# A change to a kernel

A Trainium2 kernel in raw Bass. Each change is traced through the code before it is run; then its result is given, and at the end why.

## The inputs

From the reference program:

~~~python
D_MODEL = 2048
BATCH = 1
SEQ = 512
DEPTH = 1
DEC_BATCH = 8
DEC_SEQ = 4
PAST_LEN = 2048
PAGE_SIZE = 128
HEAD_DIM = 128
MIX_WIDTH = D_MODEL
ATT_WIDTH = MIX_WIDTH // 2
N_ATT_HEADS = ATT_WIDTH // HEAD_DIM
SGU_WIDTH = MIX_WIDTH - ATT_WIDTH
N_SGU_GROUPS = SGU_WIDTH // HEAD_DIM
CHUNK = 128
BRANCHES = ((128, 1), (512, 4), (2048, 16))
ATT_WINDOW = max(w for w, _ in BRANCHES)
BAND = 128
N_KEYS = 128
N_EXPERTS = N_KEYS * N_KEYS
PEER_HEADS = 8
PEER_TOPK = 16
D_QUERY = 256
D_QHALF = D_QUERY // 2
TOK_BLOCK = 128
EPS = 1e-6
IN_SPLITS = (ATT_WIDTH, 2 * ATT_WIDTH, 3 * ATT_WIDTH, 3 * ATT_WIDTH + SGU_WIDTH)
IN_WIDTH = 3 * ATT_WIDTH + 2 * SGU_WIDTH
kernel_name = 'hybrid_dilated_sgu_peer_step'
_drawn_inputs = setup_inputs
def setup_inputs(seed: int = 0) -> dict:
    key = jax.random.key(seed)
    ks = jax.random.split(key, 24)
    f32 = jnp.float32
    def nrm(k, shape, s=1.0):
        return s * jax.random.normal(k, shape, dtype=f32)
    buf = min(ATT_WINDOW, PAST_LEN)
    return {
        'x_prompt': nrm(ks[0], (BATCH, SEQ, D_MODEL)),
        'x_sample': nrm(ks[1], (DEC_BATCH, DEC_SEQ, D_MODEL)),
        'cache_k': nrm(ks[2], (DEPTH, DEC_BATCH, buf, N_ATT_HEADS, HEAD_DIM)),
        'cache_v': nrm(ks[3], (DEPTH, DEC_BATCH, buf, N_ATT_HEADS, HEAD_DIM)),
        'c_prompt': nrm(ks[4], (BATCH, D_MODEL)),
        'c_sample': nrm(ks[5], (DEC_BATCH, D_MODEL)),
        'w_ada': nrm(ks[6], (DEPTH, D_MODEL, 6 * D_MODEL), 0.5 * D_MODEL ** -0.5),
        'b_ada': nrm(ks[7], (DEPTH, 6 * D_MODEL), 0.01),
        'g_norm1': 1.0 + nrm(ks[8], (DEPTH, D_MODEL), 0.02),
        'w_in': nrm(ks[9], (DEPTH, D_MODEL, IN_WIDTH), D_MODEL ** -0.5),
        'ln_v_g': 1.0 + nrm(ks[10], (DEPTH, SGU_WIDTH), 0.02),
        'ln_v_b': nrm(ks[11], (DEPTH, SGU_WIDTH), 0.01),
        'w_spatial': nrm(ks[12], (DEPTH, N_SGU_GROUPS, CHUNK, CHUNK), CHUNK ** -0.5),
        'b_spatial': 1.0 + nrm(ks[13], (DEPTH, N_SGU_GROUPS, CHUNK), 0.02),
        'w_out': nrm(ks[14], (DEPTH, MIX_WIDTH, D_MODEL), MIX_WIDTH ** -0.5),
        'g_norm2': 1.0 + nrm(ks[15], (DEPTH, D_MODEL), 0.02),
        'w_query': nrm(ks[16], (DEPTH, D_MODEL, PEER_HEADS * D_QUERY), D_MODEL ** -0.5),
        'sub_keys': nrm(ks[17], (DEPTH, 2, N_KEYS, D_QHALF), D_QHALF ** -0.5),
        'expert_u': nrm(ks[18], (DEPTH, N_EXPERTS, D_MODEL), D_MODEL ** -0.5),
        'expert_v': nrm(ks[19], (DEPTH, N_EXPERTS, D_MODEL), 0.5),
        'g_final': 1.0 + nrm(ks[20], (D_MODEL,), 0.02),
    }
def setup_inputs(seed=0):
    import zlib
    import numpy as np
    out = dict(_drawn_inputs(seed))
    spreads = {}
    factors = {'b_ada': 3.785,
     'ln_v_g': 2.941,
     'ln_v_b': 5.659,
     'b_spatial': 8.0,
     'g_norm2': 4.566,
     'g_final': 2.86}
    for name, (base, spread) in spreads.items():
        noise = np.random.default_rng([zlib.crc32(name.encode()), seed]).standard_normal(out[name].shape)
        drawn = base * np.exp(spread * noise) if base else spread * noise
        out[name] = jnp.asarray(drawn.astype(out[name].dtype))
    for name, factor in factors.items():
        out[name] = (out[name] * factor).astype(out[name].dtype)
    return out
~~~

## The kernel

This version passes the check below. Parts that the changes do not touch are left out, as marked.

~~~python
import math
from contextlib import ExitStack
import concourse.bass as bass
from concourse import mybir
F32 = mybir.dt.float32
I32 = mybir.dt.int32
U32 = mybir.dt.uint32
ALU = mybir.AluOpType
ACT = mybir.ActivationFunctionType
AX_X = mybir.AxisListType.X
P = 128
D = 2048
KD = D // P
SEQ, NB_P = 512, 4
DECB, DECT = 8, 4
NS = DECB * DECT
BLOCKS = 5
SB = NB_P
ROWS = [P] * NB_P + [NS]
H, DH = 8, 128
AW = H * DH
G = 8
# ... lines 23 to 27 left out
NKEY = 128
PH = 8
TOPK = 16
SLOTS = PH * TOPK
NC = 512
IN_T = (3 * AW + 2 * AW) // NC
OUT_T = D // NC
# ... lines 35 to 38 left out
QUAD = 32
# ... lines 40 to 84 left out
CT0 = TK0 + 1264
WS0 = CT0 + 3 * P
ACC0 = WS0 + G * P + G * NS
# ... lines 88 to 96 left out
DENSE = 3
GATHERED = DENSE * SLOTS
# ... lines 99 to 113 stand in the diff
    order = [(0, i, early) for i in range(EARLY_TILES)]
    order += [(0, i, everyone) for i in range(EARLY_TILES, NKEY)]
    order += [(0, i, range(DENSE - 1, DENSE)) for i in range(EARLY_TILES)]
    return order + [(1, i, everyone) for i in range(NKEY)]
TILES = dense_order()
N_LOW = NKEY + EARLY_TILES
CHUNK_AT = [m for m in range(len(TILES)) if TILES[m][1] % JS == 0]
CHUNK_OF = [sum(1 for a in CHUNK_AT if a <= m) - 1 for m in range(len(TILES))]
assert EARLY_TILES % JS == 0
FIRST_TILE = {(h, b): min(m for m, t in enumerate(TILES) if t[0] == h and b in t[2]) for h in range(2) for b in range(DENSE)}
# ... lines 124 to 132 left out
    return t_qa(p, 3) + 0.6 + 0.5 * i
T_NORM1 = 9.0
# ... lines 135 to 141 stand in the diff
T_ATT = t_in(IN_T - 1, 3) + 7.0
def t_att(h):
    return T_ATT + 3.75 * h
# ... lines 145 to 151 stand in the diff
def t_out(n, q):
    return T_OUT + 1.8 * (4 * n + q)
T_NORM2 = t_out(OUT_T - 1, 3) + 2.2
T_QB = T_NORM2 + 8.5
# ... lines 156 to 161 left out
def t_top(b, h, piece):
# ... lines 163 to 167 left out
        return TOP_2[h] + 0.7 * piece
    if b == 3:
# ... lines 170 to 183 stand in the diff
VALUE_AT = {}
OWN = []
# ... lines 186 to 192 left out
class Side:
    def __init__(self, *programs):
        self.due = [(next(p), i, p) for i, p in enumerate(programs)]
    def upto(self, t):
        while self.due and min(d[:2] for d in self.due)[0] <= t:
            t0, i, p = min(self.due, key=lambda d: d[:2])
            self.due.remove((t0, i, p))
            for nxt in p:
                assert nxt >= t0
                self.due.append((nxt, i, p))
                break
NORM_ROWS = [P] * 4 + [P, P, NS] * 2
GATE_COL = {(b, h): (b * PH + h) % 8 for b in range(BLOCKS) for h in range(PH)}
def trunk_step(nc, x_prompt, x_sample, cache_k, cache_v, c_prompt, c_sample, w_ada, b_ada, g_norm1, w_in,
# ... lines 207 to 209 left out
    with ctx:
        arena = ctx.enter_context(nc.sbuf_tensor("arena", [P, WORDS], F32))
        ps = ctx.enter_context(nc.psum_tensor("ps", [P, 8, NC], F32))
        mod_dram = nc.dram_tensor("modulation", (1 + DECB, 6 * D), F32, kind="Internal").ap()
        x1_dram = nc.dram_tensor("x_mid", (SEQ + NS, D), F32, kind="Internal").ap()
        c_dram = nc.dram_tensor("dense_coefs", (CHUNKS, P, TGS, GRP_T * JS), F32, kind="Internal").ap()
        def sem(name):
            return ctx.enter_context(nc.semaphore(name))
        def sems(name, n):
            return [sem(f"{name}{i}") for i in range(n)]
        def at(offset, *shape, rows=P):
            n = math.prod(shape)
            assert offset + n <= WORDS
            v = arena[0:rows, offset:offset + n]
            if len(shape) == 2:
                v = v.rearrange("p (a b) -> p a b", b=shape[1])
            if len(shape) == 3:
                v = v.rearrange("p (a b c) -> p a b c", b=shape[1], c=shape[2])
            return v
# ... lines 229 to 262 left out
        iota_key = const(NKEY)
        iota16 = iota_key[:, 0:TOPK]
        iota_i = at(TK0 + KD * QUAD, NKEY).bitcast(I32)
        act_sum = const(2, GRP)
        act_gelu = const(2, GRP)
        mod_t = const(2, KD, 1 + DECB)
        ws_t, wd_t = at(WS0, G, P), at(WS0 + G * P, G, NS, rows=NS)
        idx_all = at(IDX0, BLOCKS, SLOTS).bitcast(I32)
# ... lines 271 to 281 stand in the diff
        acc = at(WS0, D)
        h2 = [at(H20, D), at(H20 + D, D)] + [at(Z0 + D * i, D) for i in range(3)]
# ... lines 284 to 308 left out
        ws_in, wd_in = at(F0, G, P), at(F0 + G * P, G, NS, rows=NS)
        sub_in = at(F0 + G * P + G * NS, 2, NKEY)
        mod_row = [at(off, NC) for off in (MIX0 + 2 * D, HB0 + 2 * D, ACC0, ACC0 + NC)]
# ... lines 312 to 359 left out
        def heads_of(b, h):
            return PH * b + h
# ... lines 362 to 370 stand in the diff
        ww_loaded, ww_used = sems("ww_loaded", W_RING), sem("ww_used")
        quarter_full, quarter_copied = sem("quarter_full"), sem("quarter_copied")
        turn_full, turn_free = sems("turn_full", 3), sems("turn_free", 3)
# ... lines 374 to 397 left out
        u_loaded, v_loaded = sems("u_loaded", RING), sems("v_loaded", RING)
        def value_home(t):
            of_u, n = VALUE_AT[t]
            return (u_slot if of_u else v_slot)[n % RING], (u_loaded if of_u else v_loaded)[n % RING], 16 * (n // RING + 1)
# ... lines 402 to 410 stand in the diff
        y_stored = sem("y_stored")
        pieces = {}
# ... lines 413 to 441 left out
        def _(pe):
            TT, MM = nc.tensor.transpose, nc.tensor.matmul
            def turn_many(key, sources):
                bank = take_turn(pe, key)
                at_col = 0
# ... lines 447 to 649 left out
            def turns_b(name, nth, src, t0):
                for b in range(2, BLOCKS):
                    yield t0 + b - 2
                    if b == 2 and name == "hb":
                        pe.wait_ge(qry_copied, 2 * PH - 2)
                        pe.wait_ge(sca_copied, 4 * (PH - 2))
                    pe.wait_ge(norm_h, nth + b - 2 + 1)
                    for g in range(4):
                        turn_many((name, b, g), [(src[b - 2][0:ROWS[b], (4 * g + k) * P:(4 * g + k + 1) * P], ROWS[b], P) for k in range(4)])
# ... lines 659 to 684 left out
            def mix_b():
                for i in range(2):
                    for b in range(2, BLOCKS):
                        yield t_mix(i, b)
                        pe.wait_ge(ln_done, b + 1)
                        r = ROWS[b]
                        bank = take_turn(pe, ("m", b, i))
                        for g in range(4):
                            w = ws_t if b < NB_P else wd_t
                            ins = MM(ps[0:r, bank, g * P:(g + 1) * P], w[0:r, 4 * i + g, 0:r],
                                     z1[0:r, b - 2, (4 * i + g) * P:(4 * i + g + 1) * P], start=True, stop=True)
                        turned(ins, ("m", b, i))
                    for b in range(2, BLOCKS):
                        yield t_mix(i, b) + 2.0
                        wait_turn_taken(pe, ("m", b, i))
                        turn_many(("mt", b, i), [(z2[0:ROWS[b], b - 2, (4 * i + g) * P:(4 * i + g + 1) * P], ROWS[b], P) for g in range(4)])
            def attention_b():
# ... lines 702 to 799 left out
            def project_out():
                for n in range(OUT_T):
                    for q in range(4):
                        yield t_out(n, q)
                        if n + q == 0:
                            wait_turn_taken(pe, ("ot", DECB - 1))
                            pe.wait_ge(ss_free, DECB)
                        w = w_quarter(W_OUT + 4 * n + q)
                        project_quarter(mix_tb, w, q, outb_free, 2 * n, IN_T + n)
                    yield t_out(n, 3) + 1.2
                    fold(("of", n), IN_T + n + 1)
            def query_b():
                for p in range(PH // 2):
                    for q in range(4):
                        yield t_qb(p, q)
                        if p + q == 0:
                            wait_norm_turned(pe, [("h2b", b, g) for b in range(2, BLOCKS) for g in range(4)])
# ... lines 817 to 819 left out
                    for i in range(2):
# ... lines 821 to 825 left out
                        for j in range(2):
                            for b in range(2, BLOCKS):
                                ins = MM(ps[0:ROWS[b], 6 + j, (b - 2) * NKEY:(b - 1) * NKEY], qry_b[j][:, cols_b(b)], sub_t[:, j, :],
                                         start=True, stop=True)
                        ins.then_inc(scb_full, 1)
            def build_dense():
                for b in range(DENSE):
                    yield C_FROM[b] + 0.4
                    pe.wait_ge(coef_done, SLOTS // GRP * (b + 1))
                    pe.wait_ge(keys_split, b + 1)
                    if b:
                        pe.wait_ge(quad_taken, QUADS * b)
# ... lines 838 to 865 stand in the diff
                    yield t_tile(m)
                    if m == 0:
                        pe.wait_ge(quad_taken, QUADS * (DENSE - 1))
                        pe.wait_ge(scb_copied, 6 * PH)
                        pe.wait_ge(qry_copied, 4 * PH - 2)
                    if m == EARLY_TILES:
                        pe.wait_ge(quad_taken, QUADS * DENSE)
                    tile_loaded(m)
                    for b in TILES[m][2]:
                        ins = tile_of_block(m, b)
                    ins.then_inc(tile_used, 1)
                yield t_tile(N_LOW)
                for b in range(DENSE):
                    if b:
                        pe.wait_ge(low_free, 2 * b)
                    for m in range(N_LOW, N_LOW + V_DENSE):
                        tile_loaded(m)
                        ins = tile_of_block(m, b)
                        if b == DENSE - 1:
                            ins.then_inc(tile_used, 1)
                for m in range(N_LOW + V_DENSE, len(TILES)):
# ... lines 887 to 889 left out
                    ins.then_inc(tile_used, 1)
            side = Side(query_a(), turns_b("hb", 4, x_b, T_TURN1), project_in(), mix_b(), attention_b(), sample_keys(),
# ... lines 892 to 897 left out
            pe.wait_ge(fin_sq[1], 2)
            for i in range(2):
                if i:
                    pe.wait_ge(fin_x[1], 2)
# ... lines 902 to 905 left out
        def _(act):
            A = nc.scalar
            act.wait_ge(in_c, 32)
            A.activation(c_in, c_in, ACT.Silu).then_inc(silu_done, 1)
# ... lines 910 to 915 left out
            def sqrt_of(u):
                act.wait_ge(norm_ms, u + 1)
                s = stat[0:NORM_ROWS[u], u:u + 1]
                A.activation(s, s, ACT.Sqrt).then_inc(norm_rt, 1)
            def sqrt_ln(b):
                act.wait_ge(ln_var, b + 1)
                s = stat[0:ROWS[b], 10 + b:11 + b]
                A.activation(s, s, ACT.Sqrt).then_inc(ln_rt, 1)
            act.wait_ge(pool_const, 10)
            take(("c",), c_t[:, :, 0:1 + DECB], (KD, 1 + DECB))
            def in_a(i):
# ... lines 927 to 940 left out
                for b in range(2):
                    A.activation(dst[:, b, half * NC:(half + 1) * NC], ps[:, banks[b], :],
                                 ACT.Gelu if name in "gu" else ACT.Copy).then_inc(in_free, 1)
# ... lines 944 to 1045 left out
            def gates():
                for b in range(BLOCKS):
                    for h in range(PH):
                        if b + h:
                            yield t_top(b, h, 4)
                            gate(b, h)
# ... lines 1052 to 1059 left out
            def turns_b(name, dst, t0):
                for b in range(2, BLOCKS):
                    yield t0 + b - 2 + 0.1
                    if b == 2 and name == "hb":
                        act.wait_ge(idx_ready, heads_of(0, PH - 2))
                    for g in range(4):
                        if name == "hb" and b < NB_P:
                            bank = wait_turn_full(act, (name, b, g))
                            for k in range(4):
                                shift, scale = (mod_t[:, part, 4 * g + k, 0:1] for part in range(2))
                                ins = A.activation(dst[:, 4 * g + k, cols_b(b)], ps[:, bank, k * P:(k + 1) * P], ACT.Identity, bias=shift, scale=scale)
                            turn_taken(ins, (name, b, g))
                        else:
                            take((name, b, g), dst[:, 4 * g:4 * g + 4, cols_b(b)], (4, ROWS[b]))
# ... lines 1074 to 1103 left out
            def mix_b():
                yield T_LN + 5.0
                act.wait_ge(ln_done, BLOCKS)
                act.dma_start(sgp, z1[0:NS, 2, :]).then_inc(sgu_stored, 16)
                act.wait_ge(idx_ready, heads_of(0, PH))
                for i in range(2):
                    for b in range(2, BLOCKS):
                        yield t_mix(i, b) + 2.1
                        take(("mt", b, i), mix_tb[:, H + 4 * i:H + 4 * i + 4, cols_b(b)], (4, ROWS[b]))
            def attention_b():
                for h in range(H):
# ... lines 1115 to 1130 left out
                    A.copy(mix_tb[:, h, 0:2 * P], ps[:, 4, 0:2 * P]).then_inc(o_free, 1)
            def sample_keys():
# ... lines 1133 to 1135 left out
                for n in range(H * DECB):
# ... lines 1137 to 1142 left out
                    if n % H >= 4:
                        A.copy(key_t[n % 2][:, :, width:width + NS], k_st[:, 2 * pair:2 * pair + 2, :]).then_inc(keys_new, 1)
                    for i in range(2):
                        take(("kt", n, i), key_t[n % 2][:, i, 0:width], (width,))
            def sample_values():
                for b in range(DECB):
                    yield t_soft(b) + 0.8
                    act.wait_ge(s_biased, b + 1)
                    A.activation(prob_s, prob_s, ACT.Exp, bias=stat[:, 60:61], accum_out=stat[:, 61:62]).then_inc(s_exped, 1)
# ... lines 1152 to 1156 left out
                    A.copy(prob_st[0:NS, CH, :], ps[0:NS, bank, (CH - 4) * P:(CH - 3) * P]).then_inc(new_turned, 1)
# ... lines 1158 to 1162 left out
                    A.copy(att_s, ps[:, 4, 0:2 * P].rearrange("p (g n) -> p g n", n=P)).then_inc(os_free, 1)
# ... lines 1164 to 1170 left out
            def project_out():
                for n in range(OUT_T):
                    yield t_out(n, 3) + 1.1
                    act.wait_ge(quarter_full, IN_T + n + 1)
                    if n:
                        wait_turn_full(act, ("of", n - 1))
                    A.copy(partial, ps[:, 4, :]).then_inc(quarter_copied, 1)
            def query_b():
                for p in range(PH // 2):
                    for i in range(2):
# ... lines 1181 to 1187 left out
                        for j in range(2):
                            A.copy(qry_b[j], ps[:, 2 + 2 * i + j, 0:NB_COLS]).then_inc(qry_copied, 1)
# ... lines 1190 to 1193 left out
            def scores_b(h):
                act.wait_ge(scb_full, h + 1)
                for j in range(2):
                    for b in range(2, BLOCKS):
                        r = ROWS[b]
                        A.copy(sc_sb[b][0:r, h, j, :], ps[0:r, 6 + j, (b - 2) * NKEY:(b - 1) * NKEY]).then_inc(scb_copied, 1)
            def gelus(n):
# ... lines 1201 to 1203 left out
                A.activation(act_gelu[:, n % 2, :], act_sum[:, n % 2, :], ACT.Gelu).then_inc(gelu_done, 1)
            def build_dense():
                for b in range(DENSE):
# ... lines 1207 to 1219 stand in the diff
                            wait_tile(act, ("out", OUT_T - 1))
                        A.copy(stage[part % 2].rearrange("p c t j -> p t c j")[:, at_t:at_t + 4, :, :],
                               ps[:, n % 2, :].rearrange("p (t c j) -> p t c j", t=4, j=JS)).then_inc(quad_taken, 1)
                        if n % 8 == 7:
                            act.wait_ge(quad_taken, n + 1)
                            act.dma_start(c_dram[:, :, part, :].rearrange("c p x -> p c x"),
                                          stage[part % 2].rearrange("p c t j -> p c (t j)")).then_inc(stage_stored[part % 2], 16)
            def reload():
# ... lines 1228 to 1237 left out
                act.dma_start(gate2_kept, mod_dram[0, 5 * D:6 * D].partition_broadcast(P)).then_inc(kept_loaded, 16)
# ... lines 1239 to 1246 left out
                act.dma_start(gate2_kept_s, bass.AP(row.tensor, row.offset, [[6 * D, DECB], [0, DECT], [1, D]])).then_inc(kept_s_loaded, 16)
            def halves(b):
                return [slice(HALF * i, HALF * i + HALF) for i in range(2)]
            def square(b, i, junk):
                c = (66 + b, (90, 91)[b == SB])[i] if b >= DENSE else 66 + b
                cols = halves(b)[i] if b >= DENSE else slice(0, D)
                A.activation(junk, h2[b][0:ROWS[b], cols], ACT.Square, accum_out=stat[0:ROWS[b], c:c + 1]).then_inc(fin_sq[b // DENSE], 1)
            def root(b):
                act.wait_ge(fin_ms[b // DENSE], b % DENSE + 1)
                s1 = stat[0:ROWS[b], 66 + b:67 + b]
                A.activation(s1, s1, ACT.Sqrt).then_inc(fin_rt[b // DENSE], 1)
            def store(b):
                for i, cols in enumerate(halves(b) if b == SB else (slice(0, D),)):
                    act.wait_ge(fin_y[b // DENSE], b % DENSE + 1 + i)
                    act.dma_start(y_of[b][:, cols], h2[b][0:ROWS[b], cols]).then_inc(y_stored, 16)
            def finish(b, s):
# ... lines 1263 to 1267 left out
                if after == LAG + 3:
                    if b == SB:
                        A.activation(stat[0:NS, 95:96], stat[0:NS, 0:1], ACT.Sqrt)
                    else:
                        act.wait_ge(low_free, 2 * DENSE)
                    for i in range(2):
                        act.wait_ge(fin_x[1], 2 + i if b == SB else 1)
                        if b < SB and i:
                            act.wait_ge(fin_sq[1], 1)
                        square(b, i, v_slot[i][0:NS, 0:HALF] if b == SB else ps[:, 0:2, :].rearrange("p a n -> p (a n)"))
                if after == LAG + 4:
# ... lines 1279 to 1302 stand in the diff
            act.wait_ge(kb_stored, 48)
            act.wait_ge(sgu_stored, 16)
        @block.vector
        def _(dv):
# ... lines 1307 to 1541 left out
            def choose(b, h):
# ... lines 1543 to 1574 left out
                wide = [ROWS[b], TOPK, TOPK]
# ... lines 1576 to 1616 left out
            def choices():
                for b in range(BLOCKS):
                    for h in range(PH):
                        if b + h:
                            yield t_top(b, h, 0)
                            scores_ready(b, h)
                            for piece, _ in enumerate(choose(b, h)):
                                yield t_top(b, h, piece + 1)
            def gates():
                for b in range(BLOCKS):
                    for h in range(PH):
                        if b + h:
                            yield t_top(b, h, 5)
                            gate_end(b, h)
            def norm1_b():
# ... lines 1632 to 1646 left out
            def mix_b():
# ... lines 1648 to 1665 left out
            def attention_b():
# ... lines 1667 to 1692 left out
            def mask_queries(b):
                m = q_mask[b % 2]
                own = bass.AP(m.tensor, m.offset, [m.ap[0], [NS + DECT, H], [1, DECT]])
                V.tensor_copy(own, q_st[:, :, DECT * b:DECT * b + DECT]).then_inc(q_masked, 1)
            def sample_scores():
# ... lines 1698 to 1732 left out
            def project_out():
# ... lines 1734 to 1761 left out
                for i in range(3):
                    yield T_NORM2 + 4.0 + i
# ... lines 1764 to 1766 left out
                    modulate(7 + i, x_b[i], x_b[i], *((scale2_bp, shift2_bp) if i < 2 else (scale2_bs, shift2_bs)))
            def build_dense():
# ... lines 1769 to 1794 stand in the diff
                dv.wait_ge(gelu_done, n + 1)
                if b < NB_P:
                    dv.wait_ge(gate_done, heads_of(b, j // TOPK + 1))
                V.tensor_tensor(gates[:, j:j + GRP], act_gelu[:, n % 2, :], gates[:, j:j + GRP], ALU.mult).then_inc(coef_done, 1)
            def add(t):
                b, j = STREAM[t]
                scale = (gate_all[:, b, :] if b < NB_P else gate_rep)[:, j:j + 1]
                dv.wait_ge(coef_done, t // GRP + 1)
# ... lines 1803 to 1809 stand in the diff
                    dv.wait_ge(fin_x[1], 1)
                if j == 0:
                    V.tensor_scalar(acc, value, scale, None, ALU.mult).then_inc(add_done, 1)
                else:
                    V.scalar_tensor_tensor(out=acc, in0=value, scalar=scale, in1=acc, op0=ALU.mult, op1=ALU.add).then_inc(add_done, 1)
            def end_half(half, b):
                for c in range(2):
                    cols = slice(half * HALF + c * NC, half * HALF + (c + 1) * NC)
                    sums = ps[:, BANK[half, b] + c, :]
                    link(V.tensor_tensor(sums, sums, gate2_kept[:, cols], ALU.mult))
                    ins = V.tensor_tensor(h2[b][:, cols], h2[b][:, cols], sums, ALU.add)
                    if half == 0:
                        ins.then_inc(low_free, 1)
                    else:
                        ins.then_inc(fin_x[0], 1)
            def end_low():
                yield T_LOW
                dv.wait_ge(tile_used, N_LOW)
                dv.wait_ge(x1_back, 48)
                dv.wait_ge(kept_loaded, 32)
                for b in range(DENSE):
                    end_half(0, b)
            def mean(b):
                ms = stat[0:ROWS[b], 66 + b:67 + b]
                dv.wait_ge(fin_sq[b // DENSE], b + 1 if b < DENSE else 2 * (b - DENSE + 1))
                if b >= DENSE:
                    other = 91 if b == SB else 90
                    link(V.tensor_tensor(ms, ms, stat[0:ROWS[b], other:other + 1], ALU.add))
                V.tensor_scalar(ms, ms, 1.0 / D, EPS, ALU.mult, ALU.add).then_inc(fin_ms[b // DENSE], 1)
            def scale_rows(b):
                r, ms = ROWS[b], stat[0:ROWS[b], 66 + b:67 + b]
                dv.wait_ge(fin_rt[b // DENSE], b % DENSE + 1)
                link(V.reciprocal(ms, ms))
                for cols in (slice(0, HALF), slice(HALF, D)) if b == SB else (slice(0, D),):
                    V.scalar_tensor_tensor(out=h2[b][0:r, cols], in0=h2[b][0:r, cols], scalar=ms, in1=gfin_kept[0:r, cols],
                                           op0=ALU.mult, op1=ALU.mult).then_inc(fin_y[b // DENSE], 1)
            def finish(b, s):
                after = s - FINAL[b]
                if after == LAG + 1:
                    dv.wait_ge(add_done, FINAL[b] + 1 - GATHERED)
                    dv.wait_ge(fin_loaded[b - DENSE], 16)
                    if b == SB:
                        dv.wait_ge(kept_s_loaded, 16)
                        sums = ps[0:NS, 0:2, :].rearrange("p a n -> p (a n)")
                        for i in range(2):
# ... lines 1855 to 1857 left out
                            V.tensor_tensor(h2[b][0:NS, cols], h2[b][0:NS, cols], sums, ALU.add).then_inc(fin_x[1], 1)
                    else:
                        dv.wait_ge(kept_loaded, 32)
                        link(V.tensor_tensor(acc, acc, gate2_kept, ALU.mult))
                        V.tensor_tensor(h2[b], h2[b], acc, ALU.add).then_inc(fin_x[1], 1)
                if after == LAG + 4:
# ... lines 1864 to 1870 stand in the diff
                    b, j = STREAM[s]
                    n, k = s // GRP, s % GRP
# ... lines 1873 to 1880 left out
                    V.tensor_tensor_reduce(out=u_slot[s % RING], in0=u_slot[s % RING], in1=h2[b], scale=1.0, scalar=0.0,
# ... lines 1882 to 1884 left out
                for b in range(DENSE, BLOCKS):
                    finish(b, s)
# ... lines 1887 to 1899 stand in the diff
                if u >= R_RING:
                    sp.wait_ge(wr_used, u - R_RING + 1)
# ... lines 1902 to 1908 left out
            def load_mod(part, dst_p, dst_s, s_p, s_s):
                cols = slice(part * D, (part + 1) * D)
                if dst_p is not None:
                    sp.dma_start(dst_p, mod_dram[0, cols].partition_broadcast(P)).then_inc(s_p, 16)
                if dst_s is not None:
                    row = mod_dram[1, cols]
                    sp.dma_start(dst_s[0:NS, :], bass.AP(row.tensor, row.offset, [[6 * D, DECB], [0, DECT], [1, D]])).then_inc(s_s, 16)
            def load_in_b(i, q):
                load_w(W_IN + 4 * i + q, quarter(w_in_v, COL0[IN_B[i][0]] + int(IN_B[i][1]), q))
            sp.dma_start(c_in[0:1, :], c_prompt).then_inc(in_c, 16)
            sp.dma_start(c_in[1:1 + DECB, :], c_sample).then_inc(in_c, 16)
# ... lines 1920 to 1988 left out
            wait_turn_full(sp, ("kt", H * DECB - 1, 1))
            load_w(W_OUT, quarter(w_out_v, 0, 0))
            load_mod(2, gate1_bp, gate1_bs, x1b_loaded, x1b_loaded)
            sp.wait_ge(ss_full, H * DECB)
            load_x(1)
            sp.wait_ge(os_full, 2 * DECB - 1)
            for u in range(1, 3):
                load_w(W_OUT + u, quarter(w_out_v, u // 4, u % 4))
            wait_turn_full(sp, ("ot", DECB - 1))
# ... lines 1998 to 2010 left out
            for i, b in enumerate((2, 3, SB)):
# ... lines 2012 to 2017 left out
                load_w(W_QB + u, quarter(w_query_v, u // 4, u % 4))
            sp.wait_ge(ww_used, W_QB + 16)
# ... lines 2020 to 2044 stand in the diff
            def step(ins):
                steps[0] += 1
# ... lines 2047 to 2051 left out
            def spread(row, *dims):
                return bass.AP(row.tensor, row.offset, [*dims, [0, QUAD], [1, NC]])
            def load_bada(n):
                if n < 2:
                    for part in range(2):
                        rows = slice(2 * QUAD * part, 2 * QUAD * (part + 1))
                        pool.dma_start(mod_row[n][rows, :], spread(b_ada[0, part * D + n * 2 * NC:], [NC, 2])).then_inc(bada_loaded[n], 16)
# ... lines 2059 to 2068 stand in the diff
            for c in range(2):
                step(nc.gpsimd.iota(tmp_i[1][:, (NEAR + c) * P:(NEAR + c + 1) * P].rearrange("p (m r) -> p m r", r=2).bitcast(I32),
                                    pattern=[[-16, 64], [-2, 2]], base=PAST - c, channel_multiplier=0))
            step(nc.gpsimd.iota(tmp_i[1][:, (CH - 1) * P:NK].rearrange("p (m r) -> p m r", r=4).bitcast(I32),
                                pattern=[[-16, 32], [-1, 4]], base=PAST - 1024, channel_multiplier=0))
            step(nc.gpsimd.iota(tmp_i[1][:, NK:NKS].rearrange("p (b t) -> p b t", t=DECT).bitcast(I32),
                                pattern=[[0, DECB], [-1, DECT]], base=0, channel_multiplier=0))
            step(nc.gpsimd.memset(c_t, 0.0))
            step(nc.gpsimd.iota(iota_i, pattern=[[1, NKEY]], base=0, channel_multiplier=0))
            step(nc.gpsimd.iota(slope_s.bitcast(I32), pattern=[[0, 1]], base=0, channel_multiplier=1))
# ... lines 2079 to 2088 stand in the diff
                pool.dma_start(g1_rows[n][2 * QUAD:P, :], spread(g_norm1[0, n * 2 * NC:], [NC, 2])).then_inc(in_g1, 16)
            pool.dma_start(g2_rows, spread(g_norm2[0, :], [NC, 4])).then_inc(in_g2, 16)
            step(nc.gpsimd.memset(bias_new, 0.0))
            v = bias_new.rearrange("p b (k t) -> p b k t", t=DECT)
            step(nc.gpsimd.affine_select(out=v, in_=v, compare_op=ALU.is_equal, fill=NEG, base=0,
                                         pattern=[[1, DECB], [-1, DECB], [0, DECT]], channel_multiplier=0))
            pool.dma_start(bs_p, b_spatial[0].rearrange("g t -> t g"), allow_slow_non_contiguous=True).then_inc(in_misc, 16)
            for b in range(DECB):
                r = slice(DECT * b, DECT * b + DECT)
                pool.dma_start(bs_s[r, :], b_spatial[0, :, 0:DECT].rearrange("g t -> t g"), allow_slow_non_contiguous=True).then_inc(in_misc, 16)
            pool.dma_start(ln_g_a, ln_v_g[0].partition_broadcast(P)).then_inc(in_misc, 16)
            pool.dma_start(ln_b_a, ln_v_b[0].partition_broadcast(P)).then_inc(in_misc, 16)
            for n in range(2):
                wait_turn_full(pool, ("mr", n))
                load_bada(4 + n)
            for n in range(2, GROUPS):
# ... lines 2105 to 2113 stand in the diff
                pool.dma_start(x1_a[b], x_of[b]).then_inc(x1a_loaded, 16)
            pool.wait_ge(ln_done, 2)
            pool.dma_start(gate1_a, mod_dram[0, 2 * D:3 * D].partition_broadcast(P)).then_inc(x1a_loaded, 16)
            pool.wait_ge(o_full, H)
            pool.dma_start(shift2_a, mod_dram[0, 3 * D:4 * D].partition_broadcast(P)).then_inc(mod2a_loaded, 16)
# ... lines 2119 to 2129 left out
            for s in range(END + LAG):
# ... lines 2131 to 2144 left out
                if t >= GATHERED:
                    of_u, n = VALUE_AT[t]
                    if t == GATHERED:
                        for i in range(2):
                            pool.wait_ge(stage_stored[i], 16 * TGS // 2)
# ... lines 2150 to 2153 left out
                    value, loaded, _ = value_home(t)
# ... lines 2155 to 2175 left out
~~~

## The check

Each version is built for the chip and then run in the instruction-level simulator with its race detector on. The run must end, and the outputs must be finite and agree with the reference within bounds. A version can fail by a data race, a semaphore race, a deadlock, NaN or inf, wrong values, a read of memory that it has not written, or a refusal by the build. The simulator fills memory that was never written with NaN and refuses most reads of bytes that still belong to an earlier tile.

## Change 1, to the kernel above

~~~diff
--- before.py
+++ after.py
@@ -99,15 +99,15 @@
 HALF = D // 2
 GRP_T = 32
 TGS = DENSE * P // GRP_T
-JS = 8
+JS = 4
 CHUNKS = NKEY // JS
-V_DENSE = 4
-EARLY_TILES = 40
-PAIRS = P // 2
+V_DENSE = 6
+C_RING = 3
+EARLY_TILES = 64
 QUADS = P // 4
 STAGE0 = R0 + RING * D
 CB0 = HB0
-VD0 = CB0 + 2 * TGS * JS * GRP_T
+VD0 = CB0 + C_RING * TGS * JS * GRP_T
 assert VD0 + V_DENSE * HALF <= Z0
 def dense_order():
     everyone, early = range(DENSE), range(DENSE - 1)
@@ -135,7 +135,7 @@
 T_TURN1 = 30.0
 T_IN = 33.8
 def t_in(i, q):
-    return T_IN + 1.8 * (4 * i + q)
+    return T_IN + 2.4 * (4 * i + q)
 T_LN = t_in(5, 3) + 2.5
 def t_mix(half, b):
     return t_in(6 + half, 3) + 2.0 + 0.4 * (b - 2)
@@ -145,7 +145,7 @@
 T_S = t_att(H - 1) + 6.0
 def t_key(n):
     h = n % H
-    return T_S + 2.0 + 6.6 * (n // H) + (0.6 * h if h < 4 else 4.5 + 0.6 * (h - 4))
+    return T_S + 2.0 + 3.6 * (n // H) + (0.4 * h if h < 4 else 2.0 + 0.4 * (h - 4))
 def t_soft(b):
     return t_key(H * (b + 1)) + 0.3
 T_OUT = t_soft(DECB - 1) + 5.0
@@ -170,14 +170,15 @@
         return 330 + 12.0 * h + 2 * piece
     return 440 + 7.0 * h + piece
 C_FROM = [131.0, 258.0, 385.5]
-C_STEP = [1.8, 0.75, 0.27]
-def t_pair(b, g):
-    return C_FROM[b] + 1.0 + C_STEP[b] * g
+C_STEP = [3.6, 0.9, 0.4]
+def t_quad(b, q):
+    return C_FROM[b] + 1.0 + C_STEP[b] * q
 def t_tile(m):
     if m < EARLY_TILES:
-        return t_pair(1, PAIRS) + 3.0 + (t_pair(2, PAIRS) - t_pair(1, PAIRS) - 4.0) * m / EARLY_TILES
-    return t_pair(2, PAIRS) + 2.0
-T_LOW = 470
+        return t_quad(1, QUADS) + 3.0 + (C_FROM[2] - t_quad(1, QUADS) - 4.0) * m / EARLY_TILES
+    return t_quad(2, QUADS) + 2.0
+T_LOW = 474
+T_HIGH = 534
 T_X1 = 402
 T_KEPT = 434
 T_SAMPLE = 499
@@ -271,11 +272,11 @@
         gate_all = at(IDX0 + BLOCKS * SLOTS, BLOCKS, SLOTS)
         idx_rep = at(IDX0 + 2 * BLOCKS * SLOTS, NS).bitcast(I32)
         gate_rep = at(IDX0 + 2 * BLOCKS * SLOTS + NS, NS)
-        slot_keys, slot_t = at(ACC0 + 4 * P, 2, P), at(CT0, 3, P)
-        one_hot = [at(ACC0 + 4 * P * i, 2, 2, P) for i in range(2)]
-        keys_int = at(ACC0, 2, P).bitcast(I32)
+        slot_keys, slot_t = at(WS0 + 8 * P, 2, P), at(CT0, 3, P)
+        one_hot = [at(WS0 + 8 * P * i, 2, 4 * P) for i in range(2)]
+        keys_int = at(WS0, 2, P).bitcast(I32)
         stage = [at(STAGE0 + P * GRP_T * i, CHUNKS, GRP_T, JS) for i in range(2)]
-        dense_c = [at(CB0 + TGS * JS * GRP_T * i, DENSE * P, JS) for i in range(2)]
+        dense_c = [at(CB0 + TGS * JS * GRP_T * i, DENSE * P, JS) for i in range(C_RING)]
         dense_v = [at(VD0 + HALF * i, HALF) for i in range(V_DENSE)]
         u_slot = [at(R0 + D * i, D) for i in range(RING)]
         v_slot = [at(R0 + D * (RING + i), D) for i in range(RING)]
@@ -362,9 +363,9 @@
         def cols_b(b):
             return slice((b - 2) * P, (b - 2) * P + ROWS[b])
         pool_const, tables_done = sem("pool_const"), sem("tables_done")
-        in_c, in_g1, in_g2, in_ws, in_wd, in_sub, in_misc = (sem(n) for n in ("in_c", "in_g1", "in_g2", "in_ws", "in_wd", "in_sub", "in_misc"))
+        in_c, in_g1, in_g2, in_spatial, in_sub, in_misc = (sem(n) for n in ("in_c", "in_g1", "in_g2", "in_spatial", "in_sub", "in_misc"))
         xa_loaded = sems("xa_loaded", 2)
-        bada_loaded, mod_stored = sems("bada_loaded", 4), sems("mod_stored", 4)
+        bada_loaded, mod_stored = sems("bada_loaded", 4), sem("mod_stored")
         silu_done, tri_done = sem("silu_done"), sem("tri_done")
         mod_ready, quarter_ready = sem("mod_ready"), sem("quarter_ready")
         wr_loaded, wr_used = sems("wr_loaded", R_RING), sem("wr_used")
@@ -402,9 +403,9 @@
         pool_go, u_done, add_done = sem("pool_go"), sem("u_done"), sem("add_done")
         gelu_done, coef_done = sem("gelu_done"), sem("coef_done")
         keys_split, slots_turned, slot_t_done = sem("keys_split"), sem("slots_turned"), sem("slot_t_done")
-        hot_ready, hot_used, quad_taken = sem("hot_ready"), sem("hot_used"), sem("quad_taken")
+        hot_ready, hot_scaled, hot_used, quad_taken = (sem(n) for n in ("hot_ready", "hot_scaled", "hot_used", "quad_taken"))
         stage_stored = sems("stage_stored", 2)
-        c_loaded, dv_loaded, tile_used = sems("c_loaded", 2), sems("dv_loaded", V_DENSE), sem("tile_used")
+        c_loaded, dv_loaded, tile_used = sems("c_loaded", C_RING), sems("dv_loaded", V_DENSE), sem("tile_used")
         x1_back, kept_s_loaded, low_free = sem("x1_back"), sem("kept_s_loaded"), sem("low_free")
         fin_loaded, acc_folded = sems("fin_loaded", 2), sem("acc_folded")
         fin_x, fin_sq, fin_ms, fin_rt, fin_y = (sems(n, 2) for n in ("fin_x", "fin_sq", "fin_ms", "fin_rt", "fin_y"))
@@ -838,28 +839,26 @@
                     for i, src in enumerate((gate_all[:, b, :], slot_keys[:, 0, :], slot_keys[:, 1, :])):
                         ins = TT(ps[:, 0, i * P:(i + 1) * P], src, ident)
                     ins.then_inc(slots_turned, 1)
-                    for g in range(PAIRS):
-                        yield t_pair(b, g) + 0.2
-                        n = PAIRS * b + g
-                        quad = n // 2
-                        pe.wait_ge(hot_ready, n + 1)
-                        if g % 2 == 0 and quad >= 2:
-                            pe.wait_ge(quad_taken, quad - 1)
-                        for i in range(2):
-                            at_col = (2 * (g % 2) + i) * P
-                            ins = MM(ps[:, quad % 2, at_col:at_col + P], one_hot[n % 2][:, i, 1, :], one_hot[n % 2][:, i, 0, :],
-                                     start=True, stop=True, skip_group_check=True)
+                    for q in range(QUADS):
+                        yield t_quad(b, q) + 0.4 * C_STEP[b]
+                        n = QUADS * b + q
+                        pe.wait_ge(hot_scaled, 4 * (n + 1))
+                        if n >= 2:
+                            pe.wait_ge(quad_taken, n - 1)
+                        for i in range(4):
+                            ins = MM(ps[:, n % 2, i * P:(i + 1) * P], one_hot[n % 2][:, 1, i * P:(i + 1) * P],
+                                     one_hot[n % 2][:, 0, i * P:(i + 1) * P], start=True, stop=True, skip_group_check=True)
                         ins.then_inc(hot_used, 1)
             def tile_of_block(m, b):
                 half, i, _ = TILES[m]
-                weights = dense_c[CHUNK_OF[m] % 2][:, P * b:P * b + P, i % JS]
+                weights = dense_c[CHUNK_OF[m] % C_RING][:, P * b:P * b + P, i % JS]
                 for c in range(2):
                     ins = MM(ps[:, BANK[half, b] + c, :], weights, dense_v[m % V_DENSE][:, c * NC:(c + 1) * NC],
                              start=(m == FIRST_TILE[half, b]), stop=(m == LAST_TILE[half, b]), skip_group_check=True)
                 return ins
             def tile_loaded(m):
                 u = CHUNK_OF[m]
-                pe.wait_ge(c_loaded[u % 2], 16 * (u // 2 + 1))
+                pe.wait_ge(c_loaded[u % C_RING], 16 * (u // C_RING + 1))
                 pe.wait_ge(dv_loaded[m % V_DENSE], 16 * (m // V_DENSE + 1))
             def dense():
                 for m in range(N_LOW):
@@ -1207,13 +1206,25 @@
                     yield C_FROM[b] + 0.5
                     act.wait_ge(slots_turned, b + 1)
                     if b:
-                        act.wait_ge(hot_ready, PAIRS * b)
+                        act.wait_ge(hot_ready, QUADS * b)
+                        act.wait_ge(hot_scaled, 4 * QUADS * b)
                     A.copy(slot_t, ps[:, 0, 0:3 * P].rearrange("p (i t) -> p i t", t=P)).then_inc(slot_t_done, 1)
-                    for q in range(QUADS):
-                        yield t_pair(b, 2 * q + 1) + 0.4
-                        n = QUADS * b + q
+                    for q in range(QUADS + 1):
+                        if q < QUADS:
+                            yield t_quad(b, q) + 0.2 * C_STEP[b]
+                            n = QUADS * b + q
+                            act.wait_ge(hot_ready, n + 1)
+                            if q == 0:
+                                act.wait_ge(slot_t_done, b + 1)
+                            for i in range(4):
+                                hot = one_hot[n % 2][:, 0, i * P:(i + 1) * P]
+                                A.activation(hot, hot, ACT.Copy, scale=slot_t[:, 0, 4 * q + i:4 * q + i + 1]).then_inc(hot_scaled, 1)
+                        if q == 0:
+                            continue
+                        yield t_quad(b, q) + 0.3 * C_STEP[b]
+                        n = QUADS * b + q - 1
                         part, at_t = n // 8, 4 * (n % 8)
-                        act.wait_ge(hot_used, 2 * n + 2)
+                        act.wait_ge(hot_used, n + 1)
                         if n % 8 == 0 and part >= 2:
                             act.wait_ge(stage_stored[part % 2], 16 * (part // 2))
                         if n == 0:
@@ -1279,24 +1290,28 @@
                     root(b)
                 if after == LAG + 6:
                     store(b)
+            def end_high():
+                for b in range(DENSE):
+                    yield T_HIGH + b + 0.5
+                    act.wait_ge(fin_x[0], 2 * (b + 1))
+                    if b >= 2:
+                        act.wait_ge(fin_sq[0], b - 1)
+                    square(b, 0, at(VD0 + D * (b % 2), D))
+                yield T_HIGH + 4.0
+                for b in range(DENSE):
+                    root(b)
+                yield T_HIGH + 6.0
+                for b in range(DENSE):
+                    store(b)
             side = Side(query_a(), gates(), sqrts(4, T_NORM1 + 0.2), turns_b("hb", h_tb, T_TURN1), project_in(), sqrts_ln(), mix_b(),
                         attention_b(), sample_keys(), sample_values(), project_out(), sqrts(7, T_NORM2 + 1.1),
-                        turns_b("h2b", h2_tb, T_NORM2 + 4.5), query_b(), build_dense(), reload())
+                        turns_b("h2b", h2_tb, T_NORM2 + 4.5), query_b(), build_dense(), reload(), end_high())
             for s in range(END + LAG + 8):
                 if s % GRP == GRP - 1 and s < END:
                     gelus(s // GRP)
                 for b in range(DENSE, BLOCKS):
                     finish(b, s)
                 side.upto(s)
-            for b in range(DENSE):
-                act.wait_ge(fin_x[0], 2 * (b + 1))
-                if b >= 2:
-                    act.wait_ge(fin_sq[0], b - 1)
-                square(b, 0, at(VD0 + D * (b % 2), D))
-            for b in range(DENSE):
-                root(b)
-            for b in range(DENSE):
-                store(b)
             act.wait_ge(y_stored, 16 * (BLOCKS + 1))
             act.wait_ge(kva_stored, 64)
             act.wait_ge(vb_stored, 48)
@@ -1769,26 +1784,24 @@
                 for b in range(DENSE):
                     yield C_FROM[b]
                     if b:
-                        dv.wait_ge(hot_used, PAIRS * b)
+                        dv.wait_ge(hot_used, QUADS * b)
                         dv.wait_ge(slots_turned, b)
                     dv.wait_ge(idx_ready, heads_of(b, PH))
                     first = mark(V.tensor_scalar(keys_int[:, 0, :], idx_all[:, b, :], 7, None, ALU.logical_shift_right))
                     link(V.tensor_scalar(keys_int[:, 1, :], idx_all[:, b, :], NKEY - 1, None, ALU.bitwise_and))
                     V.tensor_copy(slot_keys, keys_int).then_inc(keys_split, 1)
-                    for g in range(PAIRS):
-                        yield t_pair(b, g)
-                        n = PAIRS * b + g
-                        if g == 0:
+                    for q in range(QUADS):
+                        yield t_quad(b, q)
+                        n = QUADS * b + q
+                        if q == 0:
                             dv.wait_ge(slot_t_done, b + 1)
                             dv.wait_ge(keys_split, b + 1)
                         if n >= 2:
                             dv.wait_ge(hot_used, n - 1)
-                        for i in range(2):
-                            t = 2 * g + i
-                            V.tensor_scalar(one_hot[n % 2][:, i, 0, :], iota_key, slot_t[:, 1, t:t + 1], slot_t[:, 0, t:t + 1],
-                                            ALU.is_equal, ALU.mult)
-                            ins = V.tensor_scalar(one_hot[n % 2][:, i, 1, :], iota_key, slot_t[:, 2, t:t + 1], None, ALU.is_equal)
-                        ins.then_inc(hot_ready, 1)
+                        wide = [P, 2, 4, P]
+                        V.tensor_tensor(one_hot[n % 2].rearrange("p i (t n) -> p i t n", n=P),
+                                        iota_key.unsqueeze(1).unsqueeze(1).broadcast_to(wide),
+                                        slot_t[:, 1:3, 4 * q:4 * q + 4].unsqueeze(3).broadcast_to(wide), ALU.is_equal).then_inc(hot_ready, 1)
             def coefs(n):
                 b, j = STREAM[n * GRP]
                 gates = gate_all[:, b, :] if b < NB_P else gate_rep
@@ -1803,7 +1816,7 @@
                 value, loaded, n_loaded = value_home(t)
                 dv.wait_ge(loaded, n_loaded)
                 if t == GATHERED:
-                    dv.wait_ge(hot_used, PAIRS * DENSE)
+                    dv.wait_ge(hot_used, QUADS * DENSE)
                 else:
                     dv.wait_ge(add_done, t - GATHERED)
                 if j == 0 and b == SB:
@@ -1864,7 +1877,19 @@
                     mean(b)
                 if after == LAG + 5:
                     scale_rows(b)
-            side = Side(choices(), gates(), norm1_b(), mix_b(), attention_b(), sample_scores(), project_out(), build_dense(), end_low())
+            def end_high():
+                for b in range(DENSE):
+                    yield T_HIGH + b
+                    if b == 0:
+                        dv.wait_ge(tile_used, len(TILES))
+                    end_half(1, b)
+                yield T_HIGH + 3.5
+                for b in range(DENSE):
+                    mean(b)
+                yield T_HIGH + 5.0
+                for b in range(DENSE):
+                    scale_rows(b)
+            side = Side(choices(), gates(), norm1_b(), mix_b(), attention_b(), sample_scores(), project_out(), build_dense(), end_low(), end_high())
             dv.wait_ge(norm_h, 4)
             for s in range(END + LAG + 8):
                 if s < END:
@@ -1887,13 +1912,6 @@
                 if GATHERED <= s - LAG < END:
                     add(s - LAG)
                 side.upto(s)
-            dv.wait_ge(tile_used, len(TILES))
-            for b in range(DENSE):
-                end_half(1, b)
-            for b in range(DENSE):
-                mean(b)
-            for b in range(DENSE):
-                scale_rows(b)
         @block.sync
         def _(sp):
             def load_r(u, src):
@@ -2020,25 +2038,25 @@
             def load_chunk(u):
                 half, i, blocks = TILES[CHUNK_AT[u]]
                 parts = slice(4 * blocks[0], 4 * blocks[-1] + 4)
-                if u >= 2:
-                    sp.wait_ge(tile_used, CHUNK_AT[u - 1])
+                if u >= C_RING:
+                    sp.wait_ge(tile_used, CHUNK_AT[u - C_RING + 1])
                 for n in range(2):
                     sp.wait_ge(stage_stored[n], 8 * 4 * (blocks[-1] + 1))
-                sp.dma_start(dense_c[u % 2][:, GRP_T * parts.start:GRP_T * parts.stop, :].rearrange("p t j -> p (t j)"),
-                             c_dram[i // JS, :, parts, :].rearrange("p g x -> p (g x)")).then_inc(c_loaded[u % 2], 16)
+                sp.dma_start(dense_c[u % C_RING][:, GRP_T * parts.start:GRP_T * parts.stop, :].rearrange("p t j -> p (t j)"),
+                             c_dram[i // JS, :, parts, :].rearrange("p g x -> p (g x)")).then_inc(c_loaded[u % C_RING], 16)
             def load_tile(m):
                 half, i, _ = TILES[m]
                 if m >= V_DENSE:
                     sp.wait_ge(tile_used, m - V_DENSE + 1)
                 sp.dma_start(dense_v[m % V_DENSE], v_rows[i * NKEY:(i + 1) * NKEY, half * HALF:(half + 1) * HALF]).then_inc(dv_loaded[m % V_DENSE], 16)
-            load_chunk(0)
-            for m in range(len(TILES)):
-                load_tile(m)
-                u = CHUNK_OF[m]
-                if m == CHUNK_AT[u] + V_DENSE and u + 1 < len(CHUNK_AT) and CHUNK_AT[u + 1] != EARLY_TILES:
-                    load_chunk(u + 1)
-                if EARLY_TILES and m == EARLY_TILES + V_DENSE - 1:
-                    load_chunk(u)
+            loads = [(CHUNK_AT[max(u - C_RING + 1, 0)] + V_DENSE - 1 if m < EARLY_TILES else
+                      max(CHUNK_AT[max(u - C_RING + 1, 0)], EARLY_TILES) + V_DENSE - 1, 0, u) for u, m in enumerate(CHUNK_AT)]
+            loads += [(m, 1, m) for m in range(len(TILES))]
+            for _, of_tile, i in sorted(loads):
+                if of_tile:
+                    load_tile(i)
+                else:
+                    load_chunk(i)
         @block.gpsimd
         def _(pool):
             steps = [0]
@@ -2059,10 +2077,10 @@
                 else:
                     pool.dma_start(mod_row[n % 4], spread(b_ada[0, n * D:], [NC, 4])).then_inc(bada_loaded[n % 4], 16)
             step(nc.gpsimd.memset(wd_in, 0.0))
-            pool.dma_start(ws_in, w_spatial[0].rearrange("g t s -> t g s")).then_inc(in_ws, 16)
+            pool.dma_start(ws_in, w_spatial[0].rearrange("g t s -> t g s")).then_inc(in_spatial, 16)
             for b in range(DECB):
                 r = slice(DECT * b, DECT * b + DECT)
-                pool.dma_start(wd_in[r, :, r], w_spatial[0, :, 0:DECT, 0:DECT].rearrange("g t s -> t g s")).then_inc(in_wd, 16)
+                pool.dma_start(wd_in[r, :, r], w_spatial[0, :, 0:DECT, 0:DECT].rearrange("g t s -> t g s")).then_inc(in_spatial, 16)
             step(nc.gpsimd.iota(tmp_i[0][:, 0:SEQ].bitcast(I32), pattern=[[-1, SEQ]], base=SEQ - P, channel_multiplier=1))
             step(nc.gpsimd.iota(tmp_i[1][:, 0:NEAR * P].rearrange("p (c r) -> p c r", c=NEAR).bitcast(I32),
                                 pattern=[[-1, NEAR], [-NEAR, P]], base=NEAR * P, channel_multiplier=0))
@@ -2079,10 +2097,9 @@
             pool.dma_start(sub_in, sub_keys[0].rearrange("j n c -> n j c")).then_inc(in_sub, 16)
             for n in range(4):
                 load_bada(n)
-            pool.wait_ge(in_ws, 16)
+            pool.wait_ge(in_spatial, 16 * (1 + DECB))
             nc.gpsimd.affine_select(out=ws_in, in_=ws_in, compare_op=ALU.is_ge, fill=0.0, base=0,
                                     pattern=[[0, G], [-1, P]], channel_multiplier=1).then_inc(tri_done, 1)
-            pool.wait_ge(in_wd, 16 * DECB)
             nc.gpsimd.affine_select(out=wd_in, in_=wd_in, compare_op=ALU.is_ge, fill=0.0, base=0,
                                     pattern=[[0, G], [-1, NS]], channel_multiplier=1).then_inc(tri_done, 1)
             for n in range(2):
@@ -2105,9 +2122,8 @@
                 pool.wait_ge(mod_ready, n + 1)
                 for t in range(4):
                     cols = slice(n * D + t * NC, n * D + (t + 1) * NC)
-                    pool.dma_start(mod_dram[:, cols], mod_row[n % 4][QUAD * t:QUAD * t + 1 + DECB, :]).then_inc(mod_stored[n - 2], 16)
-            for i in range(4):
-                pool.wait_ge(mod_stored[i], 64)
+                    pool.dma_start(mod_dram[:, cols], mod_row[n % 4][QUAD * t:QUAD * t + 1 + DECB, :]).then_inc(mod_stored, 16)
+            pool.wait_ge(mod_stored, 64 * 4)
             pool.dma_start(scale2_a, mod_dram[0, 4 * D:5 * D].partition_broadcast(P)).then_inc(mod2a_loaded, 16)
             wait_tile(pool, ("in", IN_T - 1))
             for b in range(2):
~~~

### Trace

1. The diff in order.
   - JS 8 to 4, V_DENSE 4 to 6, new C_RING 3, EARLY_TILES 40 to 64; VD0 moves.
   - t_in, t_key, C_STEP and t_tile are re-timed; t_quad replaces t_pair; T_HIGH is added.
   - one_hot, slot_keys and keys_int move from ACC0 to WS0; dense_c gets three slots.
   - in_ws and in_wd merge; mod_stored becomes one semaphore; hot_scaled is added.
   - PE takes quads of four tokens (banks 0 and 1) and uses the C_RING index.
   - ACT scales the one-hots, then takes quads; end_high joins the sides of ACT and DVE.
   - DVE builds eight one-hots with one tensor_tensor; counts become QUADS.
   - SP sorts chunk and tile loads by key.
   - Pool waits on the merged semaphores.

2. Sizes. One dense_c slot is 384*4 = 1536 words, three are 4608. Six dense_v slots are 6144 words, so the end is CB0 + 10752, against 10240 before. `assert VD0 + V_DENSE * HALF <= Z0` guards it; Z0 and some of the waits before SP's first dense load are left out. Stage stays 32*32*4 = 4096 words = `P * GRP_T`. A quad copy is 4*32*4 = 512 words, one bank, with three free dims. The c_dram row is 32*4 = 128 words, and both store and load read it as (t, j). Consistent.

3. Does WS0 still hold live data? one_hot spans WS0 to WS0+2048, over ws_t and wd_t (1280 words) and part of mod_row[2] and [3], which the old one_hot also covered. `MM(... w[0:r, 4*i+g, 0:r] ...)` reads ws_t or wd_t last at t_mix(1, 4) = 33.8+2.4*31+2.0+0.8 = 111.0. DVE first overwrites at C_FROM[0] = 131. The mix output z2 is transposed by PE after `wait_turn_taken(pe, ("m", b, i))`; the consumer's body is among the left-out lines. If DVE is that consumer, it has already waited for those matmuls. No printed line puts another reader in WS0 then.

4. Overlays inside one_hot. keys_int is in slot 0, slot_keys in slot 1. Quad 0 overwrites keys_int after `keys_split`; quad 1 overwrites slot_keys after `slot_t_done`, which ACT gives after `slots_turned`. For b=1 DVE waits `hot_used` 32 before writing keys_int. PE gives hot_used only after hot_scaled, so the ACT accesses are covered too.

5. The new DVE operand: output `[P,2,4,128]`, iota with two zero steps, `slot_t[:, 1:3, 4q:4q+4]` with step 0 last. That is three free dims, and the Trainium skill gives this layout three 3-D patterns, with partitions counted apart. Index i=0 compares row 1 (high key), i=1 row 2 (low key), as before. Both inputs start in partition 0, so the quadrant hazard does not arise.

6. The scaling: `A.activation(hot, hot, ACT.Copy, scale=slot_t[:, 0, 4*q+i:...])` multiplies only the i=0 half, which was the gated half before. Scale may be a per-partition pointer according to the Trainium skill. Is slot_t ready for ACT itself? `if q == 0: act.wait_ge(slot_t_done, b + 1)` covers it. Is slot_t overwritten early at b=1? ACT waits hot_ready 32 (DVE's read) and hot_scaled 128 (its own).

7. Ring counts. PE n=0 waits hot_scaled 4; n=2 waits quad_taken 1 and writes bank 0, whose quad 0 is taken; n=95 waits 384 and quad_taken 94. Bank 0 also holds the slot transposes; PE's hot_scaled wait comes after ACT's own slot_t_done. DVE n=2 waits hot_used 1. ACT takes quad q-1 at `hot_used >= n+1` after scaling q. Scaling quad q needs only DVE, and DVE needs quad q-2 used, so no cycle forms. The last pass q=32 takes quad 31; its `continue` applies only to q=0. Yields rise: block 0 ends at 132+3.6*32.3 = 248.3, before 258.5; block 2 at 386.5+12.9 = 399.4.

8. Loads. TILES holds 64+64+64+128 = 320 and N_LOW is 192. Chunks 0, 1, 2 carry key 5, issued before tile 5; none waits on tiles. Chunk 3 has key 9 and waits tile_used 4. Slot 0 then holds chunk 0, whose tiles are 0 to 3. At the boundary, chunks 16, 17, 18 have key 69 and wait 56, 60, 64. Tiles 64 to 68 before them wait 59 to 63. All of these are reached by early tiles alone, and PE's tile 64 needs only chunk 16.

9. The resident pass: PE needs tiles 192 to 197 and chunks 48, 49 before tile_used passes 192. Chunk 49 has key 193, wait 188; chunk 50 has key 197, before tile 197, and waits tile_used CHUNK_AT[48] = 192. Tile 197 waits 192. Both are met. Tile 198 waits 193, after the b=2 pass. Does anything between need more? Chunk 51 has key 201. None does.

10. Stage waits: four parts per block, two per stage, so 32 per block; the load waits 64 and 96. Block 2's stores come only after a wait on the prior total of their stage, so 64 is not met by mixed increments.

11. Merged semaphores. in_spatial receives 1+8 DMAs and the wait is 144, the full total. mod_stored receives 4 groups times 4 DMAs = 256, waited in full. The intermediate-value hazard does not apply.

12. end_high. END = 384+128+32 = 544 is inferred, so T_HIGH+6 = 540 is reached. DVE ends halves at 534 to 536, ACT squares at 534.5 to 536.5, DVE means at 537.5, ACT roots at 538, DVE scales at 539, ACT stores at 540: each producer precedes its consumer. The DVE wait for tile_used 320 needs low_free from T_LOW 474. Junk for b=2 waits fin_sq[0] 1. kept_loaded and x1_back were waited in end_low.

13. Re-timing of the sample keys: t_soft(b)+0.8 now lands at 1.1 into the next batch, between key heads 2 and 3 rather than in the gap before head 4. Whether the turn banks tolerate that interleaving rests on left-out bodies; the keyed waits (`take`, `wait_turn_full`) follow recorded counts, and no printed line shows a cycle.

14. Forecast. No printed line fails. The riskiest new access is the one_hot region shared by DVE, ACT and PE; `pe.wait_ge(hot_scaled, 4 * (n + 1))` with `dv.wait_ge(hot_used, n - 1)` closes it. The remaining risk is a deadlock from the re-timed interleaving, or a race in the left-out layout. A pass is expected.

Verdict before the run: it passes the check (chance of passing: 72 in 100).

### Result

The version passed the check. It also gave the right result on a Trainium2 chip.

## Why change 1 passed

A near version deadlocked:

~~~text
DeadlockException: Deadlock detected!
simulate(): machine quiescent with 21 timeline(s) still parked — deadlock:
  Core 0: SP waits for ACT, ACT waits for PE, PE waits for SP.
  Core 0: SP is stuck at I-15828 (EventSemaphore, just before kernel.py:2045): stage_stored0 (Sem226) is 64 and must be >= 96. ACT I-9384 (DMACopy, kernel.py:1236) would add 16, but comes 48 instructions after I-9318, where ACT is stuck; 1 more instruction would add to it.
  Core 0: ACT is stuck at I-9318 (EventSemaphore, just before kernel.py:1211): slots_turned (Sem220) is 2 and must be >= 3. PE I-5457 (Matmult, kernel.py:840) would add 1, but comes 17 instructions after I-5436, where PE is stuck.
[cut]
~~~

From that version to this one:

~~~diff
--- before.py
+++ after.py
@@ -2050,5 +2050,6 @@
                     sp.wait_ge(tile_used, m - V_DENSE + 1)
                 sp.dma_start(dense_v[m % V_DENSE], v_rows[i * NKEY:(i + 1) * NKEY, half * HALF:(half + 1) * HALF]).then_inc(dv_loaded[m % V_DENSE], 16)
-            loads = [(CHUNK_AT[max(u - C_RING + 1, 0)] + V_DENSE - 1, 0, u) for u in range(len(CHUNK_AT))]
+            loads = [(CHUNK_AT[max(u - C_RING + 1, 0)] + V_DENSE - 1 if m < EARLY_TILES else
+                      max(CHUNK_AT[max(u - C_RING + 1, 0)], EARLY_TILES) + V_DENSE - 1, 0, u) for u, m in enumerate(CHUNK_AT)]
             loads += [(m, 1, m) for m in range(len(TILES))]
             for _, of_tile, i in sorted(loads):
~~~

The tightest place is SP's load order at the early boundary. Chunk 16 starts at tile 64 and carries all three blocks, so `load_chunk` waits for `stage_stored` 8*4*3 = 96, which exists only after ACT has stored block 2. PE builds block 2 only after early tiles 0 to 63, because its printed schedule (`t_tile`) puts them before `C_FROM[2]`.

In the near version chunk 16 has key CHUNK_AT[14]+5 = 61 and sorts before tile 61. SP parks there with tiles 61 to 63 not issued. The message shows SP at `stage_stored0` 64, needing 96; ACT at `slots_turned` 2, needing 3; and PE 17 instructions before the Matmult that would raise it. PE's own wait is cut; likely it is tile 61's `dv_loaded`.

`max(CHUNK_AT[max(u - C_RING + 1, 0)], EARLY_TILES) + V_DENSE - 1` gives chunks 16, 17 and 18 key 69. Tiles up to 68 go out first, and their ring waits reach only `tile_used` 63, so PE can finish the early tiles and build block 2. The replaced code did this with `CHUNK_AT[u + 1] != EARLY_TILES` and a load after tile `EARLY_TILES + V_DENSE - 1`. The rule comes from the code: an in-order issuer must not park on a later phase's semaphore before issuing what that phase needs.

The trace in hindsight. The forecast was right. Step 8 decided it: keys 69 and waits 56, 60 and 64 recount correctly. It weighed only `tile_used`; step 10 computed the 96, but neither step asked whether that wait holds back an early tile, which is the near version's fault.

Step 13 is false in "rather than in the gap before head 4": the old offset 1.1 fell between heads 1 and 2 (0.6 and 1.2), the gap being 1.8 to 4.5. Step 9's "after the b=2 pass" is false: `tile_used` 193 comes with that pass's first tile.

Steps 2, 3, 12 and 13 rested partly on left-out lines or an inferred END. The pass settles the doubts about layout, z2 and turn banks for this version in the simulator; the chip gave the right result separately.

To carry over. When a change deepens a ring or reorders loads on one in-order queue, check at each phase boundary every wait of the advanced load, the producer's stage semaphore as well as the ring's, against the loads still behind it.
